# A change to a kernel

A Trainium2 kernel in Tile. Each change is traced through the code before it is run; then its result is given, and at the end why.

## The inputs

From the reference program:

~~~python
D_MODEL = 1024
BATCH = 1
SEQ = 256
DEPTH = 1
SSD_EXPAND = 2
SSD_D_INNER = SSD_EXPAND * D_MODEL
SSD_HEAD_DIM = 64
SSD_N_HEADS = SSD_D_INNER // SSD_HEAD_DIM
SSD_N_GROUPS = 4
SSD_HEADS_PER_GROUP = SSD_N_HEADS // SSD_N_GROUPS
SSD_D_STATE = 128
SSD_CONV_WIDTH = 4
SSD_CONV_DIM = SSD_D_INNER + 2 * SSD_N_GROUPS * SSD_D_STATE
DT_MIN = 0.001
DT_MAX = 0.1
A_MIN = 1.0
A_MAX = 16.0
RET_N_HEADS = 8
RET_QK_HEAD_DIM = D_MODEL // RET_N_HEADS
RET_V_HEAD_DIM = 2 * RET_QK_HEAD_DIM
RET_QK_DIM = RET_N_HEADS * RET_QK_HEAD_DIM
RET_V_DIM = RET_N_HEADS * RET_V_HEAD_DIM
ROPE_BASE = 10000.0
MAX_POS_OFFSET = 4096
CHUNK = 128
FFN_DIM = 2816
FFN_RESIDUAL_WEIGHT = 0.5
N_MOD = 9
EPS = 1e-6
MIX_IN_SIZES = (SSD_D_INNER, SSD_CONV_DIM, SSD_N_HEADS, RET_QK_DIM, RET_QK_DIM,
                RET_V_DIM, RET_V_DIM, D_MODEL, D_MODEL)
MIX_IN_DIM = sum(MIX_IN_SIZES)
kernel_name = "hybrid_ssd_retention_macaron_adaln"
~~~

The reference program's inputs, by name, type and shape:

~~~text
x: float32 [1, 256, 1024]
c: float32 [1, 1024]
positions: int32 [1, 256]
ada_w: float32 [1, 1024, 9216]
ada_b: float32 [1, 9216]
norm_ffn1_w: float32 [1, 1024]
ffn1_w_in: float32 [1, 1024, 5632]
ffn1_w_out: float32 [1, 2816, 1024]
norm_mix_w: float32 [1, 1024]
mix_w_in: float32 [1, 1024, 13344]
mix_gate_b: float32 [1, 2048]
ssd_conv_w: float32 [1, 4, 3072]
ssd_conv_b: float32 [1, 3072]
ssd_dt_bias: float32 [1, 32]
ssd_a_log: float32 [1, 32]
ssd_d: float32 [1, 32]
ssd_norm_w: float32 [1, 2048]
ret_norm_w: float32 [1, 2048]
w_br_ssd: float32 [1, 2048, 1024]
w_br_ret: float32 [1, 2048, 1024]
mix_w_out: float32 [1, 1024, 1024]
norm_ffn2_w: float32 [1, 1024]
ffn2_w_in: float32 [1, 1024, 5632]
ffn2_w_out: float32 [1, 2816, 1024]
norm_final_w: float32 [1024]
~~~

## The kernel

This version passes the check below. Parts that the changes do not touch are left out, as marked.

~~~python
import math
from contextlib import ExitStack
import numpy as np
import concourse.bacc as bacc
import concourse.bass as bass
import concourse.tile as tile
from concourse import mybir
from concourse._compat import with_exitstack
from concourse.bass_utils import run_bass_kernel_spmd
F32 = mybir.dt.float32
F32R = mybir.dt.float32r
I32 = mybir.dt.int32
AF = mybir.ActivationFunctionType
ALU = mybir.AluOpType
P = 128
T = 256
D = 1024
KD = D // P
FFN = 2816
NF = FFN // P
DI = 2048
NH = 32
EPS = 1e-6
N_MOD = 9
C_Z, C_XS, C_B, C_C, C_DT = 0, 2048, 4096, 4608, 5120
C_Q, C_K, C_V, C_G, C_GS, C_GR = 5152, 6176, 7200, 9248, 11296, 12320
MIX_IN = 13344
V_N1, V_N2, V_N3, V_AB = 0, 8, 16, 24
V_CW, V_CB = 96, 192
V_GB, V_SN, V_RN = 216, 232, 248
V_DS, V_DTB, V_AL = 264, 280, 312
N_VEC = 344
U_ROW = 320
HALVES_AT = {"still": (6, 1056), "alike": (48, 1072)}
K_TRI, K_M = 0, 128
K_INV, K_SGN = 256, 257
N_CONST = 258
H_ID, H_N1, H_AB = KD * T, KD * T + P, KD * T + P + KD
N_HEAD = H_AB + 2 * KD
STAGE_BUFS = 4
HALF_BUFS = 4
SLOTS = 17
WIDE_BUFS = 5
F1 = 8
ORDER = (
# ... lines 46 to 55 left out
def constants():
    c = np.zeros((P, N_CONST), np.float32)
    i = np.arange(P)
    c[:, K_TRI:K_TRI + P] = i[:, None] <= i[None, :]
    c[:, K_M:K_M + P] = 1.0 / D
    c[:, K_INV] = 10000.0 ** (-(i % 64) / 64.0)
    c[:, K_SGN] = np.where(i < 64, -1.0, 1.0)
    lg = np.log1p(-np.exp2(-5.0 - np.arange(8)))
    rel = np.arange(T)[None, :] - i[:, None]
    dm = np.where(rel >= 0, np.exp(lg[:, None, None] * np.maximum(rel, 0)), 0.0) * P ** -0.5
    dm = np.ascontiguousarray(dm.transpose(1, 0, 2).reshape(P, 8 * T)).astype(np.float32)
    return c, dm
@with_exitstack
def layer(ctx: ExitStack, tc: tile.TileContext, a, out, packing):
    nc = tc.nc
    pe, act, dve = nc.tensor, nc.scalar, nc.vector
    cst = ctx.enter_context(tc.tile_pool(name="cst", bufs=1))
    wp = ctx.enter_context(tc.tile_pool(name="wp", bufs=1))
    sp = ctx.enter_context(tc.tile_pool(name="sp", bufs=1))
    dp = ctx.enter_context(tc.tile_pool(name="dp", bufs=1, space=bass.MemoryType.DRAM))
    pp = ctx.enter_context(tc.tile_pool(name="pp", bufs=4, space=bass.MemoryType.PSUM))
    pm = ctx.enter_context(tc.tile_pool(name="pm", bufs=4, space=bass.MemoryType.PSUM))
    for tag, n, bufs in (("am", KD, 2), ("g", KD, 2), ("eb", 4, 1), ("gap", 8, 1)):
        sp.tile([P, n], F32, tag=tag, name=tag, bufs=bufs)
    uid = [0]
    def nm(s):
        uid[0] += 1
        return f"{s}_{uid[0]}"
    def proj_ps():
        return pp.tile([P, 2, T], F32, tag="proj", name=nm("proj"))
    def misc_ps():
        return pm.tile([P, 512], F32, tag="misc", name=nm("misc"))
    def stage():
        return wp.tile([P, 2048], F32, tag="wst", name=nm("wst"), bufs=STAGE_BUFS)
    used = {}
    def fetch(st, w, lay):
        n, at_ = st.shape[1], used.get(w, 0)
        used[w] = at_ + P * n
        packing.append((w, at_, n, lay))
        nc.sync.dma_start(st, a[w][at_:at_ + P * n].rearrange("(p n) -> p n", p=P))
    def load(w, r0, nk, c0, ncol):
        st = stage()[:, :nk * ncol]
        fetch(st, w, lambda m: m[r0:r0 + nk * P, c0:c0 + ncol].reshape(nk, P, ncol)
              .transpose(1, 0, 2))
        return st.rearrange("p (k n) -> p k n", k=nk)
    def weight_halves(kind="still"):
        t = wp.tile([P, 2048 + 64], F32R, tag="wh", name=nm("wh"), bufs=HALF_BUFS)
        return tuple(t[:, at_:at_ + 1024] for at_ in HALVES_AT[kind])
    def half(v, kind="still"):
        nk, n = v.shape[1], v.shape[2]
        hi, lo = weight_halves(kind)
        hi = hi[:, :nk * n].rearrange("p (k n) -> p k n", k=nk)
        lo = lo[:, :nk * n].rearrange("p (k n) -> p k n", k=nk)
        act.copy(hi, v)
        dve.tensor_tensor(lo, v, hi.bitcast(F32), ALU.subtract)
        return hi, lo
    def split_into(hi, lo, src):
        cast = act.copy(hi, src).ins
        return cast, dve.tensor_tensor(lo, src, hi.bitcast(F32), ALU.subtract).ins
    def mm3(o, l, r, first, last, skip=False, turned=False):
        if turned:
            pe.matmul(o, l[1], r[0], start=False, stop=False, skip_group_check=skip)
            pe.matmul(o, l[0], r[0], start=False, stop=False, skip_group_check=skip)
            pe.matmul(o, l[0], r[1], start=False, stop=False, skip_group_check=skip)
            return
        pe.matmul(o, l[0], r[0], start=first, stop=False, skip_group_check=skip)
        pe.matmul(o, l[0], r[1], start=False, stop=False, skip_group_check=skip)
        pe.matmul(o, l[1], r[0], start=False, stop=last, skip_group_check=skip)
    def at(pair, *idx):
        return pair[0][idx], pair[1][idx]
    def wide_at(u, kt):
        return u[2][:, kt, :], u[3][:, kt, :]
    al = slice(None)
    k = cst.tile([P, N_CONST], F32, name="k")
    head = cst.tile([P, N_HEAD], F32, name="head")
    h = head[:, :KD * T].rearrange("p (f t) -> p f t", f=KD)
    ident = head[:, H_ID:H_ID + P]
    triu = k[:, K_TRI:K_TRI + P]
    mean_m = k[:, K_M:K_M + P]
    ones = cst.tile([P, P], F32, name="ones")
    dve.memset(ones, 1.0)
    epsc = cst.tile([P, 1], F32, name="epsc")
    dve.memset(epsc, EPS)
    phase = {"load": None, "uses": []}
    def table(name):
        ins = act.preload_act_table_set(name).ins
        for u_ in phase["uses"]:
            tc.add_manual_dep(ins, u_.name, mybir.DependencyInfo(
                mybir.DependencyClass.NoSync, mybir.DependencyReason.DATA), reason="table order")
        phase.update(load=ins, uses=[])
    def lookup(*args, **kw):
        with tc.issue_after(phase["load"]):
            phase["uses"].append(act.activation(*args, **kw).ins)
    col = cst.tile([P, N_VEC], F32, name="col")
    cb = cst.tile([P, D], F32, name="cb")
    raw = cst.tile([P, N_MOD, KD], F32, name="raw")
    modc = cst.tile([P, N_MOD, KD], F32, name="modc")
    rope_c = cst.tile([P, T], F32, name="ropec")
    rope_s = cst.tile([P, T], F32, name="ropes")
    def ada_dots(st, j, f0):
        for i in range(st.shape[1]):
            dve.scalar_tensor_tensor(st[:, i, :], st[:, i, :], 1.0, cb, ALU.mult, ALU.mult,
                                     accum_out=raw[:, j, f0 + i:f0 + i + 1])
    def ada_rows(st, j, f0):
        n = st.shape[1] // D
        fetch(st, "ada_w", lambda m: m[:, j * D + f0 * P:j * D + (f0 + n) * P].T
              .reshape(n, P, D).transpose(1, 0, 2))
        return st.rearrange("p (f k) -> p f k", f=n)
    ada_room = [stage]
    def ada_piece(j, k2):
        ada_dots(ada_rows(ada_room[0](), j, 2 * k2), j, 2 * k2)
        if k2 == KD // 2 - 1:
            dve.tensor_tensor(modc[:, j, :], raw[:, j, :],
                              col[:, V_AB + j * KD:V_AB + (j + 1) * KD], ALU.add)
    ada_todo = [(j, k2) for j in (2, 4, 3, 5, 7, 6, 8) for k2 in range(KD // 2)]
    def ada_next(*which):
        if ada_todo and (not which or ada_todo[0][0] in which):
            ada_piece(*ada_todo.pop(0))
    def rstd(parts, mean):
        ps = misc_ps()
        for i, s in enumerate(parts):
            pe.matmul(ps[:, :T], mean, s, start=i == 0, stop=i == len(parts) - 1)
        rs = sp.tile([P, T], F32, tag="rs", name=nm("rs"), bufs=2)
        t = sp.tile([P, T], F32, tag="rt", name=nm("rt"), bufs=2)
        lookup(rs, ps[:, :T], AF.Ln, bias=epsc)
        lookup(rs, rs, AF.Exp, scale=-0.5)
        dve.tensor_tensor(t, rs, rs, ALU.mult)
        dve.scalar_tensor_tensor(t, ps[:, :T], EPS, t, ALU.add, ALU.mult)
        dve.tensor_scalar(t, t, -0.5, 1.5, ALU.mult, ALU.add)
        dve.tensor_tensor(rs, rs, t, ALU.mult)
        return rs
    def new_u():
        full = [sp.tile([P, KD, U_ROW], F32R, tag=n, name=nm(n), bufs=1) for n in ("uh", "ul")]
        return tuple(t[:, :, :T] for t in full) + tuple(t[:, :, :T + 2] for t in full)
    def u_tile(u, f, t, jsh):
        sh = modc[:, jsh, f:f + 1]
        act.activation(u[0][:, f, :], t, AF.Identity, bias=sh)
        dve.scalar_tensor_tensor(u[1][:, f, :], t, sh, u[0][:, f, :].bitcast(F32),
                                 ALU.add, ALU.subtract)
    sums = []
    def square_add(f):
        if f == 0:
            sums[:] = [sp.tile([P, T], F32, tag="ssum", name=nm("ssum"), bufs=1)]
            act.activation(sums[0], h[:, f, :], AF.Square)
            return
        sq = sp.tile([P, T], F32, tag="sq", name=nm("sq"), bufs=2)
        act.activation(sq, h[:, f, :], AF.Square)
        if f < KD - 1:
            dve.tensor_tensor(sums[0], sums[0], sq, ALU.add)
        else:
            sums.append(sq)
    def scale_col(vn, jsc):
        am = sp.tile([P, KD], F32, tag="am", name=nm("am"), bufs=2)
        dve.scalar_tensor_tensor(am, modc[:, jsc, :], 1.0, col[:, vn:vn + KD], ALU.add, ALU.mult)
        return am
    ready = []
    def modulated(ha, u, jsh, w, cols, at_kt=1, c_next=None):
        rs = []
# ... lines 214 to 220 left out
            dve.tensor_tensor(t, t, rs, ALU.mult)
            u_tile(u, f, t, jsh)
        if c_next is not None:
            ready.append(half(st[:, :, P:]))
        b = sp.tile([P, 4], F32, tag="eb", name=nm("eb"), bufs=1)
        for i in range(4):
            dve.tensor_copy(b[:, i:i + 1], ps[i][:, T:T + 1])
            dve.tensor_tensor(ps[i][:, :T], ps[i][:, :T], rs, ALU.mult)
        return [(ps[i][:, :T], b[:, i:i + 1]) for i in range(4)]
    def early_project(w, cols, u, at_kt, between):
        sts = [load(w, 0, KD, c0, 256) for c0 in cols]
        ps = [proj_ps().rearrange("p f t -> p (f t)") for _ in range(2)]
        ps += [misc_ps() for _ in range(2)]
        for kh in range(2):
            hv = [half(st[:, 4 * kh:4 * kh + 4, :]) for st in sts]
            for kk in range(4):
                kt = 4 * kh + kk
                if kt == at_kt:
                    between()
                for i in range(2):
                    for f in range(2):
                        mm3(ps[2 * i + f][:, :T + 2], at(hv[i], al, kk, slice(f * P, (f + 1) * P)),
                            wide_at(u, kt), kt == 0, kt == KD - 1)
        return ps
    def pair_halves(w, c0):
        st = load(w, 0, KD, c0, 256)
        return [half(st[:, :, f * P:(f + 1) * P]) for f in range(2)]
    def pair_project(w, c0, u, ready=None):
        st = None if ready else load(w, 0, KD, c0, 256)
        ps = proj_ps()
        for f in range(2):
            hv = ready[f] if ready else half(st[:, :, f * P:(f + 1) * P])
            for kt in range(KD):
                mm3(ps[:, f, :], at(hv, al, kt), at(u, al, kt), kt == 0, kt == KD - 1,
                    turned=kt == 4)
        return ps
    def swiglu(fp, pg, pu, ah, alo, f0):
        n = pg.shape[1]
        s = fp.tile([P, 2, T], F32, tag="s", name=nm("s"), bufs=2)[:, :n, :]
        lookup(s, pg, AF.Silu)
        dve.tensor_tensor(s, s, pu, ALU.mult)
        return split_into(ah[:, f0:f0 + n, :], alo[:, f0:f0 + n, :], s)[1]
    def residual(jg, factor, am, ha, u, jsh):
        g = sp.tile([P, KD], F32, tag="g", name=nm("g"), bufs=2)
        dve.tensor_scalar(g, modc[:, jg, :], factor, None, ALU.mult)
        def shift():
            split_into(u[2][:, :, T:], u[3][:, :, T:],
                       modc[:, jsh, :].unsqueeze(2).broadcast_to([P, KD, 2]))
        def done(f, ps):
            if f == KD - 2:
                shift()
            dve.scalar_tensor_tensor(h[:, f, :], ps, g[:, f:f + 1], h[:, f, :], ALU.mult, ALU.add)
            square_add(f)
            act.activation(ha(f), h[:, f, :], AF.Copy, scale=am[:, f:f + 1])
            act.activation(u[0][:, f, :], h[:, f, :], AF.Copy, scale=am[:, f:f + 1])
            dve.tensor_tensor(u[1][:, f, :], ha(f), u[0][:, f, :].bitcast(F32), ALU.subtract)
        return done
    def contract(w, nk, acts, done, each=lambda: None):
        for f2 in range(KD // 2):
            ps = [proj_ps(), proj_ps()]
            for k0 in range(0, nk, 8):
                kn = min(8, nk - k0)
                st = load(w, k0 * P, kn, f2 * 256, 256)
                for f in range(2):
                    hv = half(st[:, :, f * P:(f + 1) * P])
                    for kt in range(kn):
                        mm3(ps[f][:, 0, :], at(hv, al, kt), acts(k0 + kt),
                            k0 + kt == 0, k0 + kt == nk - 1, turned=kt == 4)
                    if k0 + kn == nk:
                        done(f2 * 2 + f, ps[f][:, 0, :])
                each()
    w1 = "ffn1_w_in"
    with (tc.tile_pool(name="ep", bufs=1) as ep,
          tc.manual_schedule(engines={e.engine for e in (pe, act, dve, nc.sync)})):
        table("silu_and_others")
        crow = ep.tile([1, D], F32, name="crow")
        nc.sync.dma_start(crow, a["c"])
        for queue, c0, c1 in ((act, 0, 4 * T), (nc.sync, 4 * T, N_HEAD)):
            queue.dma_start(head[:, c0:c1], a["head"][:, c0:c1])
        def ada01(kt):
            st = ep.tile([P, 2 * D], F32, tag="ada", name=nm("ada"), bufs=4)
            return [ada_rows(st[:, i * D:(i + 1) * D], 1 - i, kt) for i in range(2)]
        def w01(kt):
            st = stage()
            parts = ((0,), (1,)) if kt == 0 else ((0, 1),)
            for js in parts:
                fetch(st[:, js[0] * F1 * P:(js[-1] + 1) * F1 * P], w1, lambda m, js=js: np.stack(
                    [m[kt * P:(kt + 1) * P, j * FFN:j * FFN + F1 * P] for j in js], axis=1))
            return st.rearrange("p (j n) -> p j n", j=2)
        def warm(n):
            ps = misc_ps()
            for i in range(n):
                pe.matmul(ps[:, :P], ones, ones, start=True, stop=True)
        sts, wst = [], []
        for kt in range(3):
            sts.append(ada01(kt))
            wst.append(w01(kt))
        mean1 = ep.tile([P, P], F32, name="mean1")
        dve.memset(mean1, 1.0 / D)
        bn1 = ep.tile([P, KD], F32, name="bn1")
        cps, stat = [misc_ps() for _ in range(2)], misc_ps()
        for q in range(2):
            pe.matmul(cps[q], ones[0:1, :], crow[:, q * 512:(q + 1) * 512], start=True, stop=True)
        for i in range(2):
            f0 = 4 * i
            sq = ep.tile([P, 4, T], F32, tag="sq2", name=nm("sq2"), bufs=2)
            act.activation(sq[:, 0:2, :], h[:, f0:f0 + 2, :], AF.Square)
            lookup(cb[:, i * 512:(i + 1) * 512], cps[i], AF.Silu)
            dve.tensor_tensor(sq[:, 2:4, :], h[:, f0 + 2:f0 + 4, :], h[:, f0 + 2:f0 + 4, :], ALU.mult)
            dve.tensor_tensor(sq[:, 0:2, :], sq[:, 0:2, :], sq[:, 2:4, :], ALU.add)
            if i == 1:
                dve.tensor_tensor(sq[:, 0, :], sq[:, 0, :], sq[:, 1, :], ALU.add)
            for f in range(2 - i):
                for tt in range(2):
                    pe.matmul(stat[:, tt * P:(tt + 1) * P], sq[:, f, tt * P:(tt + 1) * P], mean1,
                              start=i == f == tt == 0, stop=i == tt == 1, skip_group_check=True)
        warm(1)
        u = new_u()
        am = sp.tile([P, KD], F32, tag="am", name=nm("am"), bufs=2)
        def halves(kt):
            return tuple(zip(*[weight_halves() for _ in range(2)]))
        def highs(kt, hw, j):
            act.copy(hw[0][j], wst[kt][:, j, :])
        def lows(kt, hw, j):
            dve.tensor_tensor(hw[1][j], wst[kt][:, j, :], hw[0][j].bitcast(F32), ALU.subtract)
        def scale_col1(kt):
            act.activation(am[:, kt:kt + 1], raw[:, 1, kt:kt + 1], AF.Identity,
                           bias=bn1[:, kt:kt + 1], scale=head[:, H_N1 + kt:H_N1 + kt + 1])
        def shift_col1(kt):
            act.activation(modc[:, 0, kt:kt + 1], raw[:, 0, kt:kt + 1], AF.Identity,
                           bias=head[:, H_AB + kt:H_AB + kt + 1])
        def normed(kt, rb):
            xn = ep.tile([P, T], F32, tag="xn", name=nm("xn"), bufs=2)
            dve.scalar_tensor_tensor(xn, h[:, kt, :], am[:, kt:kt + 1], rb, ALU.mult, ALU.mult)
            return xn
        def u_high(kt, xn):
            act.activation(u[0][:, kt, :], xn, AF.Identity, bias=modc[:, 0, kt:kt + 1])
        def u_low(kt, xn):
            dve.scalar_tensor_tensor(u[1][:, kt, :], xn, modc[:, 0, kt:kt + 1],
                                     u[0][:, kt, :].bitcast(F32), ALU.add, ALU.subtract)
        def first_mms(kt, hw):
            tiles = [(j, f) for j in range(2) for f in range(F1)]
            if kt == KD - 1:
                tiles.sort(key=lambda jf: jf[1] // 2)
            for w, x in ((0, 0), (0, 1), (1, 0)):
                for j, f in tiles:
                    pe.matmul(banks[f // 2][j][:, f % 2, :], hw[w][j][:, f * P:(f + 1) * P],
                              u[x][:, kt, :], start=kt == w == x == f % 2 == 0,
                              stop=kt == KD - 1 and w == f % 2 == 1, skip_group_check=True)
        ada_dots(sts[0][0], 1, 0)
        dve.scalar_tensor_tensor(bn1, head[:, H_AB + KD:H_AB + 2 * KD], 1.0,
                                 head[:, H_N1:H_N1 + KD], ALU.add, ALU.mult)
        r = ep.tile([P, 2], F32, name="r2")
        table("sqrt_and_others")
        lookup(r, stat[:, 0:T:P], AF.Sqrt, bias=epsc)
        hw = halves(0)
        scale_col1(0)
        highs(0, hw, 0)
        dve.reciprocal(r, r)
        ps = misc_ps()
        for c in range(2):
            pe.matmul(ps[:, c * P:(c + 1) * P], r[:, c:c + 1].broadcast_to([P, P]), ident,
                      start=True, stop=True)
        warm(3)
        ada_dots(sts[0][1], 0, 0)
        xn = normed(0, ps[:, :T])
        shift_col1(0)
        u_high(0, xn)
        highs(0, hw, 1)
        rb = ep.tile([P, T], F32, name="rb")
        act.copy(rb, ps[:, :T])
        table("silu_and_others")
        lows(0, hw, 0)
        u_low(0, xn)
        lows(0, hw, 1)
        banks = [[pool() for _ in range(2)] for pool in (proj_ps, proj_ps)]
        banks += [[misc_ps().rearrange("p (f t) -> p f t", f=2) for _ in range(2)] for _ in range(2)]
        for kt in range(KD):
            if kt + 3 < KD:
                sts.append(ada01(kt + 3))
                wst.append(w01(kt + 3))
            if kt + 1 < KD:
                hw_next = halves(kt + 1)
                ada_dots(sts[kt + 1][0], 1, kt + 1)
                scale_col1(kt + 1)
                highs(kt + 1, hw_next, 0)
                ada_dots(sts[kt + 1][1], 0, kt + 1)
                xn = normed(kt + 1, rb)
                shift_col1(kt + 1)
                u_high(kt + 1, xn)
                highs(kt + 1, hw_next, 1)
                lows(kt + 1, hw_next, 0)
# ... lines 413 to 416 left out
    with tc.tile_pool(name=nm("fp"), bufs=1, reuse_waits="tile") as fp:
        ah = fp.tile([P, NF, T], F32R, name=nm("ah"))
        alo = fp.tile([P, NF, T], F32R, name=nm("al"))
        nT = fp.tile([P, KD, T], F32, name="nT")
        ada_room[0] = lambda: fp.tile([P, 2 * D], F32, tag="ada", name=nm("ada"), bufs=3)
# ... lines 422 to 425 left out
        swiglu(fp, banks[3][0], banks[3][1], ah, alo, 6)
        nc.sync.dma_start(col, a["vecs"])
        nc.sync.dma_start(k, a["consts"])
        for p2 in range(4, NF // 2):
            f0 = 2 * p2
# ... lines 431 to 434 left out
            if p2 == 8:
                posi = fp.tile([P, T], I32, name="posi")
                nc.sync.dma_start(posi, a["positions"].broadcast_to([P, T]))
                wk = fp.tile([P, 3, T], F32, name="wk")
                ang, rn, rr = wk[:, 0, :], wk[:, 1, :], wk[:, 2, :]
# ... lines 440 to 447 left out
                for dst, quarter in ((rope_s, 0.0), (rope_c, 0.25)):
# ... lines 449 to 456 left out
                    dve.tensor_scalar(rr, rr, pi_lo, -pi_lo, ALU.min, ALU.max)
                    lookup(dst, rr, AF.Sin)
                dve.tensor_scalar(rope_s, rope_s, k[:, K_SGN:K_SGN + 1], None, ALU.mult)
        table("natural_log_exp_and_others")
# ... lines 461 to 467 left out
    with tc.tile_pool(name="mx", bufs=1, reuse_waits="tile") as mx:
        def slot(shape, dt=F32, name="s"):
            return mx.tile(shape, dt, tag="slot", name=nm(name), bufs=SLOTS)
        def slot2():
            return slot([P, 4, T], F32R), slot([P, 4, T], F32R)
        def small(shape, tag, bufs=1):
            return mx.tile(shape, F32, tag=tag, name=nm(tag), bufs=bufs)
        def wide(shape, dt=F32):
            return mx.tile(shape, dt, tag="m", name=nm("m"), bufs=WIDE_BUFS)
# ... lines 477 to 480 left out
        rows = dp.tile([2, NH, P], F32, name="rows")
        def conv_pair(f0, dst):
            ps = pair_project(w_in, C_XS + f0 * P, u)
            t = mx.tile([P, 2, T], F32, tag="cv", name=nm("cv"), bufs=2)
            for f in range(2):
                def wc(tap):
                    i = V_CW + tap * 24 + f0 + f
                    return col[:, i:i + 1]
                act.activation(t[:, f, :], ps[:, f, :], AF.Identity,
                               bias=col[:, V_CB + f0 + f:V_CB + f0 + f + 1], scale=wc(3))
                for sh in (1, 2, 3):
                    dve.scalar_tensor_tensor(t[:, f, sh:], ps[:, f, :T - sh], wc(3 - sh),
                                             t[:, f, sh:], ALU.mult, ALU.add)
            lookup(dst, t, AF.Silu)
        table_of = {"e": "natural_log_exp_and_others", "s": "silu_and_others",
                    "g": "sigmoid_and_others"}
        now = ["e"]
        def need(t):
            if now[0] != t:
                now[0] = t
                table(table_of[t])
        dt, av = small([P, 2, NH], "dt"), small([P, 2, NH], "av")
        x2 = [2, NH]
        def dt_tile():
# ... lines 505 to 509 left out
            for kt in range(KD):
                uh, ul = at(u, al, kt)
                if kt:
                    pe.matmul(ps[:NH, 0, :], wd[:, kt, :NH], ul, start=False, stop=False)
                pe.matmul(ps[:2 * NH, 0, :], wd[:, kt, :], uh, start=kt == 0, stop=kt == KD - 1)
                if not kt:
                    pe.matmul(ps[:NH, 0, :], wd[:, kt, :NH], ul, start=False, stop=False)
            work = wide([P, 12, NH])
            both, ahead = work[:2 * NH, 10], work[:, 11]
            dve.tensor_tensor(both, ident[:2 * NH, :NH], ident[:2 * NH, NH:2 * NH], ALU.add)
            dtr = wide([2 * NH, T])
            act.copy(dtr, ps[:2 * NH, 0, :])
            ps = misc_ps()
            for c in range(2):
                pe.matmul(ps[:, c * NH:(c + 1) * NH], dtr[:, c * P:(c + 1) * P], both,
                          start=True, stop=True)
            v, e, s1, s2, pl = (work[:, 2 * i:2 * i + 2] for i in range(5))
            dve.tensor_tensor(v, ps[:, :64].rearrange("p (c h) -> p c h", c=2),
                              dtb.unsqueeze(1).broadcast_to([P] + x2), ALU.add)
            act.activation(e, v, AF.Abs)
            lookup(ahead, col[:, V_AL:V_AL + NH], AF.Exp)
            lookup(e, e, AF.Exp, scale=-1.0)
            dve.tensor_scalar(s1, e, 2.0, None, ALU.add)
            dve.reciprocal(s1, s1)
# ... lines 534 to 540 left out
            dve.scalar_tensor_tensor(dt, pl, 2.0, v, ALU.mult, ALU.add)
            dve.scalar_tensor_tensor(av, dt, -1.0, ahead.unsqueeze(1).broadcast_to([P] + x2),
                                     ALU.mult, ALU.mult)
        xs, zs = {}, {}
        def conv(p2):
            need("s")
            if p2 < 8:
                if p2 % 2 == 0:
                    xs[p2 // 2] = slot([P, 4, T])
                dst = xs[p2 // 2]
            else:
                dst = bT if p2 < 10 else cT
            conv_pair(2 * p2, dst[:, p2 % 2 * 2:p2 % 2 * 2 + 2, :])
        def silu_half(key, c0, p2):
            need("s")
            if p2 == 0:
                zs[key] = slot([P, 4, T])
            if key == ("z", 0):
                for f in range(4):
                    lookup(zs[key][:, f, :], first[f][0], AF.Silu, bias=first[f][1])
                return
            ps = pair_project(w_in, c0 + p2 * 256, u)
            lookup(zs[key][:, 2 * p2:2 * p2 + 2, :], ps, AF.Silu)
        ahead = small([P, 512], "bn").rearrange("p (g l) -> p g l", g=4)
        cs, dend = small([P, 2, NH], "cs"), small([P, NH], "dend")
        cbs, states, masks = [], {}, {}
        def bc_products():
            cbm = slot([P, 4, 2, P])
            for g2 in range(2):
                ps = misc_ps()
                for gg in range(2):
                    g = g2 * 2 + gg
                    pe.matmul(ps[:, gg * T:(gg + 1) * T], bT[:, g, :P], cT[:, g, :],
                              start=True, stop=True)
                ps = ps.rearrange("p (g c l) -> p g c l", g=2, c=2)
                dve.tensor_tensor(cbm[:, g2 * 2:g2 * 2 + 2, 0, :], ps[:, :, 0, :],
                                  triu.unsqueeze(1).broadcast_to([P, 2, P]), ALU.mult)
                act.copy(ahead[:, g2 * 2:g2 * 2 + 2, :], ps[:, :, 1, :])
            ps = misc_ps()
            for g in range(4):
                pe.matmul(ps[:, g * P:(g + 1) * P], bT[:, g, P:], cT[:, g, P:],
                          start=True, stop=True)
            dve.tensor_tensor(cbm[:, :, 1, :], ps.rearrange("p (g l) -> p g l", g=4),
                              triu.unsqueeze(1).broadcast_to([P, 4, P]), ALU.mult)
            cbs.append(cbm)
        def decays():
            need("e")
            ps = misc_ps()
            for c in range(2):
                pe.matmul(ps[:, c * NH:(c + 1) * NH], triu, av[:, c, :], start=True, stop=True)
            dve.tensor_copy(cs, ps[:, :64].rearrange("p (c h) -> p c h", c=2))
            ps = misc_ps()
            pe.matmul(ps[:, :NH], ones, av[:, 0, :], start=True, stop=True)
            dve.tensor_tensor(dend, ps[:, :NH], cs[:, 0, :], ALU.subtract)
            lookup(dend, dend, AF.Exp)
            ps = misc_ps()
            for c in range(2):
                pe.matmul(ps[:NH, c * P:(c + 1) * P], av[:, c, :], triu, start=True, stop=True)
            rw = wide([NH, T])
            dve.tensor_copy(rw, ps[:NH, :T])
            nc.gpsimd.dma_start(rows.rearrange("c h l -> h c l"),
                                rw.rearrange("h (c l) -> h c l", c=2))
        def ssd_states(g):
            xd = slot([P, 2, 512])
            for c in range(2):
                ps = misc_ps()
                for f in range(4):
                    pe.transpose(ps[:, f * P:(f + 1) * P], xs[g][:, f, c * P:(c + 1) * P], ident)
                dve.tensor_tensor(
                    xd[:, c, :].rearrange("p (h q) -> p h q", h=8),
                    ps.rearrange("p (h q) -> p h q", h=8),
                    dt[:, c, 8 * g:8 * g + 8].unsqueeze(2).broadcast_to([P, 8, 64]), ALU.mult)
            xe = small([P, 512], "xe")
            dve.tensor_tensor(
                xe.rearrange("p (h q) -> p h q", h=8), xd[:, 0, :].rearrange("p (h q) -> p h q", h=8),
                dend[:, 8 * g:8 * g + 8].unsqueeze(2).broadcast_to([P, 8, 64]), ALU.mult)
            states[g] = xd, xe
        def mask_rows(g):
            ec = small([P, 512], "ec", 2)
            m = [wide([P, 8, P]) for _ in range(2)]
            masks[g] = ec, m
            for c in range(2):
                nc.gpsimd.dma_start(m[c], rows[c:c + 1, 8 * g:8 * g + 8, :].broadcast_to([P, 8, P]))
            for hh in range(2):
                src = rows[1:2, 8 * g:8 * g + 8, :].rearrange("o (i two) l -> two o i l", two=2)[hh]
                nc.gpsimd.dma_start(ec[hh * 64:hh * 64 + 64, :].rearrange("p (i l) -> p i l", i=4),
                                    src.broadcast_to([64, 4, P]))
        def ssd_masks(g, c):
            need("e")
            ec, m = masks[g]
            for hl in range(8):
                hd = 8 * g + hl
                act.activation(m[c][:, hl, :], m[c][:, hl, :], AF.Relu,
                               bias=cs[:, c, hd:hd + 1], scale=-1.0)
            lookup(m[c], m[c], AF.Exp, scale=-1.0)
            if c == 1:
                lookup(ec, ec, AF.Exp)
        def mask_scores(g):
            for c in range(2):
                dve.tensor_tensor(masks[g][1][c], masks[g][1][c],
                                  cbs[0][:, g, c, :].unsqueeze(1).broadcast_to([P, 8, P]), ALU.mult)
        def ssd_back(g):
            (xd, xe), (ec, m) = states.pop(g), masks.pop(g)
            for f2 in range(2):
                py = misc_ps()
                for f in range(2):
                    for hh in range(2):
                        hl = (f2 * 2 + f) * 2 + hh
                        for c in range(2):
                            pe.matmul(py[hh * 64:hh * 64 + 64, f * T + c * P:f * T + (c + 1) * P],
                                      xd[:, c, hl * 64:hl * 64 + 64], m[c][:, hl, :],
                                      start=True, stop=True)
                for f in range(2):
                    ff = f2 * 2 + f
                    i = 4 * g + ff
                    dve.scalar_tensor_tensor(xs[g][:, ff, :], xs[g][:, ff, :], dskip[:, i:i + 1],
                                             py[:, f * T:(f + 1) * T], ALU.mult, ALU.add)
            po = misc_ps()
            for f in range(4):
                pe.matmul(po[:, f * P:(f + 1) * P], xe[:, f * P:(f + 1) * P], ahead[:, g, :],
                          start=True, stop=True)
            dve.tensor_tensor(ec, ec, po, ALU.mult)
            dve.tensor_tensor(xs[g][:, :, P:], xs[g][:, :, P:],
                              ec.rearrange("p (f l) -> p f l", f=4), ALU.add)
        hls, halves = {}, {}
        ones_r = mx.tile([P, P], F32R, tag="onesr", name="onesr", bufs=1)
        act.copy(ones_r, ones)
        def mean_halves(n, s):
            hi, lo = (mx.tile([P, T], F32R, tag=t, name=nm(t), bufs=1) for t in ("sqh", "sql"))
            cast = act.activation(hi, s, AF.Copy, scale=1.0 / n).ins
            dve.scalar_tensor_tensor(lo, s, 1.0 / n, hi.bitcast(F32), ALU.mult, ALU.subtract)
            return (hi, lo), cast
        def norm_a(g):
            y, sz = xs[g], zs["z", g]
            dve.tensor_tensor(y, y, sz, ALU.mult)
            act.activation(sz, y, AF.Square)
            dve.tensor_tensor(sz[:, 0:2, :], sz[:, 0:2, :], sz[:, 2:4, :], ALU.add)
            dve.tensor_tensor(sz[:, 0, :], sz[:, 0, :], sz[:, 1, :], ALU.add)
            halves["s", g], _ = mean_halves(512, sz[:, 0, :])
        def norm_b(g):
            need("e")
            y = xs.pop(g)
            zs.pop(("z", g))
            rs = rstd(halves.pop(("s", g)), ones_r)
            for f in range(4):
                i = V_SN + 4 * g + f
                dve.scalar_tensor_tensor(y[:, f, :], y[:, f, :], col[:, i:i + 1], rs,
                                         ALU.mult, ALU.mult)
            hl = slot2()
            split_into(hl[0], hl[1], y)
            hls["s", g] = hl
        totals, gates = {}, {}
        def branch(n, w, g, q):
            if g == 0 and q == 0:
                totals[n] = [slot([P, 4, T]) for _ in range(2)]
            hl, dst = hls[n, g], totals[n][q]
# ... lines 697 to 711 left out
        def gate_tile(n, c0, vb, p2, func):
            if p2 == 0:
                gates[n] = [slot([P, 4, T]) for _ in range(2)]
            ps = pair_project(w_in, c0 + p2 * 256, u)
            if func == AF.Sigmoid:
                need("g")
            for f in range(2):
                i = p2 * 2 + f
                (lookup if func == AF.Sigmoid else act.activation)(
                    gates[n][i // 4][:, i % 4, :], ps[:, f, :], func,
                    bias=col[:, vb + i:vb + i + 1])
        def gate_ssd():
            need("g")
            for q in range(2):
                lookup(gates["s"][q], gates["s"][q], AF.Sigmoid)
                dve.tensor_tensor(totals["s"][q], totals["s"][q], gates["s"][q], ALU.mult)
        vn, v_ps = [], []
# ... lines 729 to 743 left out
        def rotary(c0, dst):
            ps = pair_project(w_in, c0, u)
            t = mx.tile([P, 2, T], F32, tag="cv", name=nm("rt"), bufs=2)
            for lo_, hi_ in ((0, 64), (64, 0)):
                act.copy(t[lo_:lo_ + 64], ps[hi_:hi_ + 64])
            dve.tensor_tensor(t, t, rope_s.unsqueeze(1).broadcast_to([P, 2, T]), ALU.mult)
            dve.tensor_tensor(dst, ps, rope_c.unsqueeze(1).broadcast_to([P, 2, T]), ALU.mult)
            dve.tensor_tensor(dst, dst, t, ALU.add)
        qk = {}
        def rope_pair(n, c0, g):
            if g % 2 == 0:
                qk[n, g // 2] = slot([P, 4, T])
            rotary(c0 + g * 256, qk[n, g // 2][:, (g % 2) * 2:(g % 2) * 2 + 2, :])
        dms, scs, pys = {}, {}, {}
        def ret_scores(hd):
            if hd % 2 == 0:
                dm = small([P, 512], ("xe", "st", "bn", "ec")[hd // 2], 2 if hd == 6 else 1)
                nc.sync.dma_start(dm, a["dmask"][:, hd * T:(hd + 2) * T])
                dms[hd // 2] = dm.rearrange("p (h t) -> p h t", h=2)
            dmask = dms[hd // 2]
            q, kk = qk["q", hd // 4][:, hd % 4, :], qk["k", hd // 4][:, hd % 4, :]
            ps = misc_ps()
            pe.matmul(ps[:, :T], kk[:, :P], q, start=True, stop=True)
            pe.matmul(ps[:, T:T + P], kk[:, P:], q[:, P:], start=True, stop=True)
            sc = wide([P, T + P])
            dve.tensor_tensor(sc[:, :T], ps[:, :T], dmask[:, hd % 2, :], ALU.mult)
            dve.tensor_tensor(sc[:, T:], ps[:, T:T + P], dmask[:, hd % 2, :P], ALU.mult)
            scs[hd] = sc
        def ret_values(hd):
            sc, v = scs.pop(hd), vn[hd // 2][:, hd % 2]
            py = misc_ps().rearrange("p (e t) -> p e t", e=2)
            for eh in range(2):
                es = slice(eh * P, (eh + 1) * P)
                pe.matmul(py[:, eh, :], v[:, 0, es], sc[:, :T], start=True, stop=False)
                pe.matmul(py[:, eh, P:], v[:, 1, es], sc[:, T:], start=False, stop=True)
            sq = mx.tile([P, 2, T], F32, tag="cv", name=nm("rsq"), bufs=2)
            act.activation(sq, py, AF.Square)
            dve.tensor_tensor(sq[:, 0, :], sq[:, 0, :], sq[:, 1, :], ALU.add)
            hl, cast = mean_halves(256, sq[:, 0, :])
            if hd == 0:
                phase["uses"].append(cast)
# ... lines 785 to 832 left out
        def ha(f):
            return hA[f // 4][:, f % 4, :]
# ... lines 835 to 839 left out
    with tc.tile_pool(name=nm("fp"), bufs=1, reuse_waits="tile") as fp:
        ah, alo = (fp.tile([P, NF, T], F32R, name=nm(name)) for name in ("ah", "al"))
        w1 = "ffn2_w_in"
        hN = fp.tile([P, 2, D], F32, name="hN")
        gb = fp.tile([P, D], F32, name="gb")
        wf = fp.tile([P, D], F32, name="wf")
        for p2 in range(NF // 2):
            if p2 == 0:
                s = fp.tile([P, 2, T], F32, tag="s", name=nm("s"), bufs=2)
                for f in range(2):
                    lookup(s[:, f, :], first[f][0], AF.Silu, bias=first[f][1])
                    dve.scalar_tensor_tensor(s[:, f, :], first[2 + f][0], first[2 + f][1],
                                             s[:, f, :], ALU.add, ALU.mult)
# ... lines 853 to 859 left out
            if p2 == 6:
                hT = fp.tile([P, 8, 2 * P], F32, name="hT")
                hD = dp.tile([8, 32, D], F32, name="hD")
                with tc.issue_after(low):
                    for tt in range(2):
                        dve.transpose(
                            hT[:, 4 * tt:4 * tt + 4].rearrange("p j (f t) -> p j f t", f=KD),
                            h[:, :, tt * P:(tt + 1) * P].rearrange("p f (j t) -> p j f t", j=4))
                for i in range(4):
                    nc.gpsimd.dma_start(hD[:, :, i * 256:(i + 1) * 256].rearrange("b t n -> t b n"),
                                        hT[32 * i:32 * i + 32])
                nc.gpsimd.dma_start(hN, hD.rearrange("(c j) t n -> (j t) c n", c=2))
            if p2 == 1:
                nc.sync.dma_start(wf, a["norm_final_w"].broadcast_to([P, D]))
            if p2 == 6:
                g = sp.tile([P, KD], F32, tag="g", name=nm("g"), bufs=2)
                dve.tensor_scalar(g, modc[:, 8, :], 0.5, None, ALU.mult)
                grow = dp.tile([4, KD, 32], F32, name="grow")
                for i in range(4):
                    nc.gpsimd.dma_start(grow[i].rearrange("f p -> p f"), g[32 * i:32 * i + 32, :])
                nc.gpsimd.dma_start(gb, grow.rearrange("i f p -> (i f p)").unsqueeze(0)
                                    .broadcast_to([P, D]))
        table("sqrt_and_others")
        ss = fp.tile([P, 2, 4], F32, name="ss6")
        def gated(tt, ps, c0, n, i):
            cs_ = slice(c0, c0 + n)
            t = fp.tile([P, 512], F32, tag="t", name=nm("t"), bufs=2)[:, :n]
            o = hN[:, tt, cs_]
            if i == 0:
                dve.tensor_tensor(t, ps, gb[:, cs_], ALU.mult)
                ps = t
            dve.tensor_tensor(t, o, ps, ALU.add)
            q = fp.tile([P, 512], F32, tag="q", name=nm("q"), bufs=1)[:, :n]
            act.activation(q, t, AF.Square, accum_out=ss[:, tt, i:i + 1])
            dve.tensor_tensor(o, t, wf[:, cs_], ALU.mult)
        for bi in range(2):
            c0, per, split = bi * 512, 4, NF - 6 if bi else NF
            ps = [proj_ps().rearrange("p f t -> p (f t)") for _ in range(2)]
            hvs = []
            def product(o, tt, kt, part, first, last):
                mm3(o, at((ah, alo), al, kt, slice(tt * P, (tt + 1) * P)),
                    at(hvs[kt // 2], al, kt % 2, part), first, last)
            for k0 in range(0, NF, per):
                kn = min(per, NF - k0)
                st = load("ffn2_w_out", k0 * P, kn, c0, 512)
                if bi:
                    dve.tensor_tensor(st, st, gb[:, 512:].unsqueeze(1).broadcast_to([P, kn, 512]),
                                      ALU.mult)
                hvs += [half(st[:, k2:k2 + 2, :], "alike") for k2 in range(0, kn, 2)]
                for kt in range(k0, min(k0 + kn, split)):
                    for tt in range(2):
                        product(ps[tt], tt, kt, al, kt == 0, kt == (split if tt else NF) - 1)
            if not bi:
                for tt in range(2):
                    gated(tt, ps[tt], 0, 512, 0)
        dve.tensor_tensor(hN[:, 1, 512:], hN[:, 1, 512:], ps[1], ALU.add)
        for tt, q in ((0, None), (1, 0), (1, 1)):
            part = al if q is None else slice(q * T, (q + 1) * T)
            o = ps[0] if q is None else proj_ps()[:, 0, :]
            for kt in range(split, NF):
                product(o, tt, kt, part, q is not None and kt == split, kt == NF - 1)
            gated(tt, o, 512 + (q or 0) * T, 512 if q is None else T, 1 + (q or 0))
            if q == 0:
                s3 = ss[:, tt, 3:4]
                dve.tensor_tensor(s3, ss[:, tt, 0:1], ss[:, tt, 1:2], ALU.add)
                dve.tensor_scalar(s3, s3, 1.0 / D, EPS, ALU.mult, ALU.add)
                continue
            if q is None:
                dve.tensor_scalar(ss[:, 0, 3:4], ss[:, 0, 0:1], 1.0 / D, EPS, ALU.mult, ALU.add)
            r = ss[:, tt, 1 + (q or 0):2 + (q or 0)]
            lookup(r, r, AF.Sqrt, bias=ss[:, tt, 3:4], scale=1.0 / D)
            dve.reciprocal(r, r)
            rows = slice(tt * P, (tt + 1) * P)
            lo_, up = hN[:, tt, :384], hN[:, tt, 384:]
            if tt == 0:
                act.activation(hN[:, 0, :], hN[:, 0, :], AF.Copy, scale=r)
                nc.sync.dma_start(out[rows, :], hN[:, 0, :])
            else:
                dve.tensor_scalar(up, up, r, None, ALU.mult)
                nc.sync.dma_start(out[rows, 384:], up)
                act.activation(lo_, lo_, AF.Copy, scale=r)
                act.dma_start(out[rows, :384], lo_)
_SHAPES = {
# ... lines 943 to 947 left out
_BLOCKED = ("ada_w", "ffn1_w_in", "ffn1_w_out", "mix_w_in", "w_br_ssd", "w_br_ret", "mix_w_out",
            "ffn2_w_in", "ffn2_w_out")
_VECS = ("norm_ffn1_w", "norm_mix_w", "norm_ffn2_w", "ada_b", "ssd_conv_w", "ssd_conv_b",
         "mix_gate_b", "ssd_norm_w", "ret_norm_w")
def kernel(**inputs):
# ... lines 953 to 968 left out
    d = np.repeat(np.asarray(inputs["ssd_d"]).reshape(NH // 2, 2).T, 64, axis=0)
    rows = [np.broadcast_to(np.asarray(inputs[n]).reshape(1, NH), (P, NH))
            for n in ("ssd_dt_bias", "ssd_a_log")]
    given["vecs"] = np.ascontiguousarray(np.concatenate([np.concatenate(vecs).T, d, *rows], axis=1))
# ... lines 973 to 977 left out
    for name, v in given.items():
        arrays[f"in_{name}_dram"] = v
        shape = (v.size,) if name in _BLOCKED else v.shape
        aps[name] = nc.dram_tensor(f"in_{name}_dram", shape, mybir.dt.from_np(v.dtype),
                                   kind="ExternalInput").ap()
    out = nc.dram_tensor("out_0_dram", (T, D), F32, kind="ExternalOutput").ap()
# ... lines 984 to 994 left out
~~~

## The check

Each version is built for the chip and then run in the instruction-level simulator with its race detector on. The run must end, and the outputs must be finite and agree with the reference within bounds. A version can fail by a data race, a semaphore race, a deadlock, NaN or inf, wrong values, a read of memory that it has not written, or a refusal by the build. The simulator fills memory that was never written with NaN and refuses most reads of bytes that still belong to an earlier tile. Tile gives a tile its slot at its first write; tiles of one tag take their slots in the order in which the code first writes them, while other ready work may be reordered; a deadlock over slots is found when the kernel is built. The race detector takes semaphore waits and drains, with what follows from them, as order. Queue order serves between TensorE's matmuls and transposes, except in the row-tile case below; on another engine it does not order a compute instruction's write after an earlier compute instruction's read, whatever the distance. It also counts as data races, when nothing orders them, two engines on one PSUM bank and 32-partition quadrant, reads included; two matmuls from different row tiles of one tiling mode into one bank and quadrant; and two Pool instructions in which different Q7 cores both read or both write the same 16 partitions, the cores being counted from each operand's start partition. A wait on an engine's compute instruction covers its earlier compute instructions. Most reads of SBUF or PSUM bytes last written under another tensor's name are refused, padding included.

## Change 1, to the kernel above

~~~diff
--- before.py
+++ after.py
@@ -133,9 +133,7 @@
     triu = k[:, K_TRI:K_TRI + P]
     mean_m = k[:, K_M:K_M + P]
     ones = cst.tile([P, P], F32, name="ones")
-    dve.memset(ones, 1.0)
     epsc = cst.tile([P, 1], F32, name="epsc")
-    dve.memset(epsc, EPS)
     phase = {"load": None, "uses": []}
     def table(name):
         ins = act.preload_act_table_set(name).ins
@@ -293,10 +291,13 @@
     with (tc.tile_pool(name="ep", bufs=1) as ep,
           tc.manual_schedule(engines={e.engine for e in (pe, act, dve, nc.sync)})):
         table("silu_and_others")
-        crow = ep.tile([1, D], F32, name="crow")
-        nc.sync.dma_start(crow, a["c"])
+        crow = ep.tile([P, D], F32, name="crow")
+        dve.memset(crow, 0.0)
+        dve.memset(ones, 1.0)
+        dve.memset(epsc, EPS)
         for queue, c0, c1 in ((act, 0, 4 * T), (nc.sync, 4 * T, N_HEAD)):
             queue.dma_start(head[:, c0:c1], a["head"][:, c0:c1])
+        nc.sync.dma_start(crow[0:P:32, :], a["c"].broadcast_to([4, D]))
         def ada01(kt):
             st = ep.tile([P, 2 * D], F32, tag="ada", name=nm("ada"), bufs=4)
             return [ada_rows(st[:, i * D:(i + 1) * D], 1 - i, kt) for i in range(2)]
@@ -318,23 +319,23 @@
         mean1 = ep.tile([P, P], F32, name="mean1")
         dve.memset(mean1, 1.0 / D)
         bn1 = ep.tile([P, KD], F32, name="bn1")
-        cps, stat = [misc_ps() for _ in range(2)], misc_ps()
-        for q in range(2):
-            pe.matmul(cps[q], ones[0:1, :], crow[:, q * 512:(q + 1) * 512], start=True, stop=True)
+        dve.stream_shuffle(cb, crow, [0] * 32)
+        lookup(cb, cb, AF.Silu)
+        stat = misc_ps()
+        warm(12)
         for i in range(2):
             f0 = 4 * i
             sq = ep.tile([P, 4, T], F32, tag="sq2", name=nm("sq2"), bufs=2)
             act.activation(sq[:, 0:2, :], h[:, f0:f0 + 2, :], AF.Square)
-            lookup(cb[:, i * 512:(i + 1) * 512], cps[i], AF.Silu)
             dve.tensor_tensor(sq[:, 2:4, :], h[:, f0 + 2:f0 + 4, :], h[:, f0 + 2:f0 + 4, :], ALU.mult)
-            dve.tensor_tensor(sq[:, 0:2, :], sq[:, 0:2, :], sq[:, 2:4, :], ALU.add)
-            if i == 1:
-                dve.tensor_tensor(sq[:, 0, :], sq[:, 0, :], sq[:, 1, :], ALU.add)
-            for f in range(2 - i):
+            if i == 0:
+                dve.tensor_tensor(sq[:, 0:2, :], sq[:, 0:2, :], sq[:, 2:4, :], ALU.add)
+            for f in range(2 * i + 2):
                 for tt in range(2):
                     pe.matmul(stat[:, tt * P:(tt + 1) * P], sq[:, f, tt * P:(tt + 1) * P], mean1,
-                              start=i == f == tt == 0, stop=i == tt == 1, skip_group_check=True)
-        warm(1)
+                              start=i == f == tt == 0, stop=tt == 1 and f == 3,
+                              skip_group_check=True)
+        warm(3)
         u = new_u()
         am = sp.tile([P, KD], F32, tag="am", name=nm("am"), bufs=2)
         def halves(kt):
~~~

### Trace

1. The hunks in order.
- Hunk 1: the memsets of `ones` [128,128] and `epsc` [128,1] leave the top level.
- Hunk 2: `crow` in pool `ep` grows from [1,1024] to [128,1024] fp32 and is zeroed. The two memsets reappear inside the `manual_schedule` block. The `c` load becomes `crow[0:P:32, :]` from `a["c"].broadcast_to([4, D])`, after the `head` loads.
- Hunk 3a: the `cps` matmuls and their two "misc" tiles go. `dve.stream_shuffle(cb, crow, [0] * 32)` and an in-place Silu fill `cb`. `warm(12)` is added.
- Hunk 3b: the `sq` adds and the `stat` loop bounds and `stop` flag change. `warm(1)` becomes `warm(3)`.

2. Moved memsets. Is `ones` or `epsc` read before its write? The first read of `ones` is now `warm(12)`, and the first read of `epsc` is `lookup(r, stat[:, 0:T:P], AF.Sqrt, bias=epsc)`. Both are traced after `dve.memset(ones, 1.0)` and `dve.memset(epsc, EPS)`, so Tile records read after write. The helper definitions between the old and new places issue nothing.

3. Space. The allocator reserves a [1, D] tile's bytes on all 128 partitions, so `crow` costs 4 KiB per partition before and after. No growth.

4. The DMA into `crow[0:P:32, :]`. The destination is partitions 0, 32, 64, 96, each 1024 fp32 contiguous, with the partition step in dim 0. Is it legal? The Trainium skill, page "DMA: Bandwidth & Descriptors", says the descriptor generator takes the partition from dim 0 only and warns against partition steps in later dims; it also allows a source that repeats. Here dim 0 alone steps partitions, each destination element is named once, and both sides are fp32, so no cast is asked of the sync queue. The rule that dim 0 must step exactly one row is stated for compute engines, not DMA. Whether a DMA's dim 0 may step 32 rows, the Trainium skill does not say; this stays a residual risk of refusal.

5. Order on `crow`. `dve.memset(crow, 0.0)` writes all 128 partitions, the DMA overwrites four of them, the shuffle reads. All three name the same tile in trace order, so the DMA waits on the memset and the shuffle waits on the DMA. Can the wait on the sync queue close a cycle? The memset has no input, and it is the first VectorE instruction of the block, so it ends and the sync queue moves on to `ada01` and `w01`. All bytes the shuffle reads are written under the name `crow`, thanks to the memset.

6. The shuffle. The mask has 32 entries, and the reshape block is a 32-way permute. With `[0] * 32`, every output lane of a quadrant takes lane 0 of that quadrant: partitions 0..31 take partition 0, 32..63 take 32, 64..95 take 64, 96..127 take 96. These are exactly the four rows loaded with `c`. Input and output both start at partition 0, one SBUF input, fp32 on both sides. The old code gave `ones[0:1].T @ crow`, that is `c` on every partition, then Silu; the new `cb` is `silu(c)` on all 128 partitions and 1024 columns. `lookup(cb, cb, AF.Silu)` runs under `table("silu_and_others")`, still active, and is entered in `phase["uses"]` ahead of the sqrt table load. `ada_dots` reads `cb` later in the trace.

7. Queue neighbours. VectorE: memsets, `mean1`, shuffle (waits on the DMA), the squares. ScalarE: table load, `head` DMA issue, Silu (waits on the shuffle), then Square. The ScalarE squares wait behind the Silu, which depends only on VectorE and the sync queue. No instruction on that chain waits on a square or a matmul, so there is no cycle.

8. The `stat` sum. Trip i=0: ScalarE writes `sq[:, 0:2]` = h0², h1²; VectorE writes `sq[:, 2:4]` = h2², h3²; the add gives slots 0, 1 = h0²+h2², h1²+h3²; `range(2)` feeds f=0,1. Trip i=1, second "sq2" buffer: slots 0..3 = h4², h5², h6², h7², no add, `range(4)` feeds f=0..3. All eight feature tiles enter once for each tt: 4 + 8 = 12 matmuls. Each contracts 128 partitions against 1/1024, so the result is the mean of squares per token, as before.

9. The flags. `start=i == f == tt == 0` holds only for the first matmul. The Trainium skill, page "PSUM — Partial Sum Buffer", says that flag clears the written-bits of the whole bank in the quadrants written. So (0,0,0) overwrites columns 0..127; (0,0,1) finds bits clear on columns 128..255 and overwrites; the other ten add. `stop=tt == 1 and f == 3` is reached only at i=1, f=3, tt=1, the last matmul. Could `warm(12)` clear the bits of `stat`? Its tile is a separate "misc" tile, a [128,512] fp32 full bank, and its twelve matmuls precede the first `stat` write on TensorE, where matmuls complete in program order. `warm(3)` uses another tile while `stat` is live, so another bank.

10. "misc" slots, four of them, in order of first write: warm(12) tile, `stat`, warm(3) tile, the broadcast `ps`, the second `warm(3)` tile, then four tiles of `banks`. The fifth needs one release: the warm(12) tile has only TensorE writers, all earlier. `stat` is released after the Sqrt `lookup`, and `ps` after `normed(0, ps[:, :T])` and `act.copy(rb, ps[:, :T])`. All are traced before `banks` is first written. The old sequence held six tiles before `banks`; the new holds five, and the slot assignment of later tiles is still drawn from released slots. The call of `first_mms` lies in lines left out.

11. Removed waits. The `cps` matmuls ordered the Silu after `crow`; the shuffle now carries that. Without the i=1 adds, the matmuls for f=0,1 read ScalarE's output and those for f=2,3 read VectorE's output directly, each a tracked read after write on `sq`. No ScalarE read of PSUM remains in this stretch until `stat`, which is read after its last matmul.

12. Weighing. No fault follows from the printed lines. The riskiest new access is the shuffle's read of `crow`: `dve.memset(crow, 0.0)` covers the unwritten partitions, and `crow[0:P:32, :]` matches the lane the mask selects in each quadrant. What remains possible is a refusal of the stepped partition slice or of the shuffle's form. The forecast is a pass.

Verdict before the run: it passes the check (chance of passing: 82 in 100).

### Result

The version passed the check.

## Why change 1 passed

A near version read memory that it had not written, or went out of bounds:

~~~text
RuntimeError: Attempt to read data for sbuf tensor crow_94 (id: 16) accessed memory that's partially uninitialized
~~~

From that version to this one:

~~~diff
--- before.py
+++ after.py
@@ -134,7 +134,5 @@
     mean_m = k[:, K_M:K_M + P]
     ones = cst.tile([P, P], F32, name="ones")
-    dve.memset(ones, 1.0)
     epsc = cst.tile([P, 1], F32, name="epsc")
-    dve.memset(epsc, EPS)
     phase = {"load": None, "uses": []}
     def table(name):
@@ -295,7 +293,10 @@
         table("silu_and_others")
         crow = ep.tile([P, D], F32, name="crow")
-        nc.sync.dma_start(crow[0:P:32, :], a["c"].broadcast_to([4, D]))
+        dve.memset(crow, 0.0)
+        dve.memset(ones, 1.0)
+        dve.memset(epsc, EPS)
         for queue, c0, c1 in ((act, 0, 4 * T), (nc.sync, 4 * T, N_HEAD)):
             queue.dma_start(head[:, c0:c1], a["head"][:, c0:c1])
+        nc.sync.dma_start(crow[0:P:32, :], a["c"].broadcast_to([4, D]))
         def ada01(kt):
             st = ep.tile([P, 2 * D], F32, tag="ada", name=nm("ada"), bufs=4)
~~~

The place most likely to break is `dve.stream_shuffle(cb, crow, [0] * 32)`. Its input operand is the whole [128, 1024] tile `crow`, while `nc.sync.dma_start(crow[0:P:32, :], ...)` writes only partitions 0, 32, 64 and 96. The other 124 partitions are written by `dve.memset(crow, 0.0)` alone.

The near version had the DMA and no such memset, and stopped with "Attempt to read data for sbuf tensor crow_94 ... partially uninitialized". The message names the tile but not the reader. The shuffle is the only printed reader of `crow`, so it is likely the one refused.

The rule comes from the message: the simulator wants the operand's whole access pattern written, whichever lanes the mask selects. Whether unselected lanes matter on the chip was not run.

The memset is traced before the DMA, so Tile makes the DMA wait for it and the four rows of `c` survive. With the two in the opposite order, the zeros would overwrite `c` (not run). The moved memsets of `ones` and `epsc` do not touch `crow`.

The trace in hindsight. Steps 5 and 6 decided it: step 5 named the memset as the writer of every byte the shuffle reads, before the DMA in trace order.

Step 6 rested on a guess that the mask applies per 32-partition quadrant; the matching outputs agree with it in the simulator but do not prove it, since all four rows hold `c` and partition 0 feeding every lane would give the same values. Step 4's doubt about a DMA whose dim 0 steps 32 partitions is settled for the build and the simulator, not for the chip. Step 10 relied on left-out lines for the call of `first_mms`. The counts hold: 4 + 8 = 12 matmuls into `stat`, ten of them adding, and five "misc" tiles before `banks` against six earlier.

To carry over. When a DMA fills only some partitions of a tile and a shuffle then takes the whole tile as input, check that every partition of that operand is written under the tile's name, and that the filling memset is traced before the DMA.
